# A change to a kernel

A Trainium2 kernel in Tile. Each change is traced through the code before it is run; then its result is given, and at the end why.

## The inputs

From the reference program:

~~~python
D_MODEL = 1024
BATCH = 1
SEQ = 512
DEPTH = 2
CHUNK = 64
Q_BLOCK = 128
D_MIX = D_MODEL
SSD_WIDTH = D_MIX // 2
SSD_HEAD_DIM = 64
SSD_HEADS = SSD_WIDTH // SSD_HEAD_DIM
SSD_GROUPS = 2
SSD_HPG = SSD_HEADS // SSD_GROUPS
SSD_STATE = 128
SSD_CONV = 4
SSD_CONV_DIM = SSD_WIDTH + 2 * SSD_GROUPS * SSD_STATE
SSD_IN = SSD_WIDTH + SSD_CONV_DIM + SSD_HEADS
FOX_WIDTH = D_MIX // 4
FOX_HEAD_DIM = 64
FOX_HEADS = FOX_WIDTH // FOX_HEAD_DIM
FOX_IN = 3 * FOX_WIDTH + FOX_HEADS
SCONV_WIDTH = D_MIX - SSD_WIDTH - FOX_WIDTH
SCONV_K = 3
SCONV_IN = 3 * SCONV_WIDTH
D_IN_PROJ = SSD_IN + FOX_IN + SCONV_IN
D_FF = 2816
ALPHA = (2 * DEPTH) ** 0.25
BETA = (8 * DEPTH) ** -0.25
LN_EPS = 1e-5
RMS_EPS = 1e-5
N_SUB = 3
kernel_name = "hybrid_ssd_fox_shortconv_macaron_deepnorm_adaln"
_first_inputs = setup_inputs
_narrow_inputs = setup_inputs
~~~

The reference program's inputs, by name, type and shape:

~~~text
x: float32 [1, 512, 1024]
c: float32 [1, 1024]
ln_in_g: float32 [1024]
ln_in_b: float32 [1024]
ada_w: float32 [2, 1024, 9216]
ada_b: float32 [2, 9216]
ffn1_w_in: float32 [2, 1024, 5632]
ffn1_w_out: float32 [2, 2816, 1024]
mix_w_in: float32 [2, 1024, 3084]
mix_w_out: float32 [2, 1024, 1024]
ssd_conv_w: float32 [2, 4, 1024]
ssd_conv_b: float32 [2, 1024]
ssd_dt_bias: float32 [2, 8]
ssd_a_log: float32 [2, 8]
ssd_d: float32 [2, 8]
ssd_norm_g: float32 [2, 512]
fox_f_bias: float32 [2, 4]
sconv_w: float32 [2, 3, 256]
ffn2_w_in: float32 [2, 1024, 5632]
ffn2_w_out: float32 [2, 2816, 1024]
ln_g: float32 [2, 3, 1024]
ln_b: float32 [2, 3, 1024]
~~~

## The kernel

This version passes the check below. Parts that the changes do not touch are left out, as marked.

~~~python
from contextlib import ExitStack
import concourse.bass as bass
import concourse.tile as tile
from concourse import mybir
from concourse._compat import with_exitstack
from concourse.masks import make_identity
F32 = mybir.dt.float32
F32R = mybir.dt.float32r
BF16 = mybir.dt.bfloat16
AF = mybir.ActivationFunctionType
ALU = mybir.AluOpType
AX = mybir.AxisListType
P = 128
D = 1024
T = 512
NT = T // P
KD = D // P
DFF = 2816
NPAIR = DFF // 256
DEPTH = 2
ALPHA = (2 * DEPTH) ** 0.25
LN_EPS = 1e-5
RMS_EPS = 1e-5
NEG = -1.0e30
NLONG = 15
NTMP = 9
NW = 5
NRAW = 9
GROUPS = (range(0, 3), range(3, 6), range(6, 8), range(8, NPAIR))
POS = 1
BPOS = 2
TICK = object()
CR = (1.0, 0.7)
C_Z, C_XS, C_B, C_C, C_DT = 0, 512, 1024, 1280, 1536
C_Q, C_K, C_V, C_F = 1544, 1800, 2056, 2312
C_SB, C_SC, C_SX = 2316, 2572, 2828
class InOrder:
    def __init__(self, tc, eng):
        self.tc, self.eng, self.prev, self.on = tc, eng, None, False
    def __getattr__(self, name):
        f = getattr(self.eng, name)
        def call(*a, **k):
            ins = f(*a, **k)
            if self.on:
                if self.prev is not None:
                    issue_after(self.tc, ins, self.prev)
                self.prev = ins
            return ins
        return call
def issue_after(tc, ins, prev):
    tc.add_manual_dep(ins.ins, prev.ins.name,
                      mybir.DependencyInfo(mybir.DependencyClass.NoSync, mybir.DependencyReason.DATA),
                      reason="issue order")
@with_exitstack
def trunk(ctx, tc, x, c, ln_in_g, ln_in_b, ada_w, ada_b, ffn1_w_in, ffn1_w_out,
          mix_w_in, mix_w_out, ssd_conv_w, ssd_conv_b, ssd_dt_bias, ssd_a_log,
          ssd_d, ssd_norm_g, fox_f_bias, sconv_w, ffn2_w_in, ffn2_w_out,
          ln_g, ln_b, out):
    nc = tc.nc
    pool, sp = nc.gpsimd, nc.sync
    pe, dve, act = (InOrder(tc, e) for e in (nc.tensor, nc.vector, nc.scalar))
    const = ctx.enter_context(tc.tile_pool(name="const", bufs=1))
    rawp = ctx.enter_context(tc.tile_pool(name="rawp", bufs=NRAW))
    sump = ctx.enter_context(tc.tile_pool(name="sump", bufs=6))
    whp = ctx.enter_context(tc.tile_pool(name="whp", bufs=NW))
    wlp = ctx.enter_context(tc.tile_pool(name="wlp", bufs=NW))
    lp = ctx.enter_context(tc.tile_pool(name="lp", bufs=NLONG))
    tp = ctx.enter_context(tc.tile_pool(name="tp", bufs=NTMP))
    hp = ctx.enter_context(tc.tile_pool(name="hp", bufs=1))
    sm = ctx.enter_context(tc.tile_pool(name="sm", bufs=3))
    psa = ctx.enter_context(tc.tile_pool(name="psa", bufs=8, space=bass.MemoryType.PSUM))
    def pa(shape, name):
        return psa.tile(shape, F32, tag="a", name=name)
    pb = pa
    def big(shape, dt, name):
        return sump.tile(shape, dt, tag="b", name=name)
    def raw4(shape, name, dt=F32):
        return rawp.tile(shape, dt, tag="q", name=name)
    def slot(shape, dt, name):
        return lp.tile(shape, dt, tag="s", name=name)
    def tmp(shape, name, dt=F32):
        return tp.tile(shape, dt, tag="t", name=name)
    def mm3(ps, lh, ll, rh, rl, first, last):
        pe.matmul(ps, ll, rh, start=first, stop=False)
        pe.matmul(ps, lh, rl, start=False, stop=False)
        mm_last[0] = pe.matmul(ps, lh, rh, start=False, stop=last)
    mm_last = [None]
    def after(ins, prev):
        if prev is not None:
            issue_after(tc, ins, prev)
    ident = const.tile([P, P], F32, name="ident")
    make_identity(nc, ident)
    ones = const.tile([P, P], F32, name="ones")
    pool.memset(ones, 1.0)
    mhalf = const.tile([P, 2], F32, name="mhalf")
    pool.memset(mhalf, -0.5)
    cT = const.tile([P, KD], F32, name="cT")
    xt = [const.tile([P, D], F32, name=f"x{t}") for t in range(NT)]
    def load_x(t):
        sp.dma_start(xt[t], x[0, t * P:(t + 1) * P, :])
    R_CW, R_CB, R_SW, R_NG, NROW = 72, 104, 112, 118, 122
    vT = [const.tile([P, NROW], F32, name=f"vT{l}") for l in range(DEPTH)]
    lnT = const.tile([P, 96], F32, name="lnT")
    firstT = const.tile([P, 32], F32, name="firstT")
    def rows_v(l):
        rows = slot([NROW, P], F32, f"rows{l}")
        act.dma_start(rows[0:72, :], ada_b[l].rearrange("(r p) -> r p", p=P))
        act.dma_start(rows[R_CW:R_CB, :], ssd_conv_w[l].rearrange("k (c p) -> (k c) p", p=P))
        act.dma_start(rows[R_CB:R_SW, :], ssd_conv_b[l].rearrange("(c p) -> c p", p=P))
        act.dma_start(rows[R_SW:R_NG, :], sconv_w[l].rearrange("k (c p) -> (k c) p", p=P))
        act.dma_start(rows[R_NG:NROW, :], ssd_norm_g[l].rearrange("(c p) -> c p", p=P))
        return rows
    def rows_ln():
        rows = slot([96, P], F32, "rowsl")
        act.dma_start(rows[0:48, :], ln_g.rearrange("l j (r p) -> (l j r) p", p=P))
        act.dma_start(rows[48:96, :], ln_b.rearrange("l j (r p) -> (l j r) p", p=P))
        return rows
    def rows_first():
        rows = slot([32, P], F32, "rowsf")
        sp.dma_start(rows[0:16, :], ada_b[0, 0:2 * D].rearrange("(r p) -> r p", p=P))
        sp.dma_start(rows[16:24, :], ln_in_g.rearrange("(r p) -> r p", p=P))
        sp.dma_start(rows[24:32, :], ln_in_b.rearrange("(r p) -> r p", p=P))
        return rows
    def columns(dst, rows):
        n = rows.shape[0]
        ps = pb([P, n], f"pv_{dst.tensor.name}")
        pe.transpose(ps, rows, ident[0:n, 0:n])
        dve.tensor_copy(dst, ps)
    identb = const.tile([P, P], BF16, name="identb")
    onesr = const.tile([P, P], F32R, name="onesr")
    upper = const.tile([P, P], F32, name="upper")
    slowr = const.tile([P, P], F32R, name="slowr")
    slow = const.tile([P, P], F32, name="slow")
    qb = const.tile([P, 2, 2, P], F32R, name="qb")
    negmb = const.tile([P, P], BF16, name="negmb")
    sgn12 = const.tile([P, 12], F32, name="sgn12")
    def masks():
        dve.tensor_copy(identb, ident)
        dve.tensor_copy(onesr, ones)
        pool.affine_select(upper, ones, pattern=[[1, P]], compare_op=ALU.is_ge, fill=0.0,
                           base=0, channel_multiplier=-1)
        pool.affine_select(slow, ones, pattern=[[-1, P]], compare_op=ALU.is_gt, fill=0.0,
                           base=0, channel_multiplier=1)
        dve.tensor_copy(slowr, slow)
        negm = tmp([P, P], "negm")
        pool.memset(negm, 0.0)
        for p in range(2):
            dve.tensor_copy(qb[:, :, p, :], negm[:, 0:2].unsqueeze(2).to_broadcast([P, 2, P]))
            for o in (64 - 64 * p, 96 - 64 * p):
                e = ident[o:o + 4, o:o + 4].rearrange("a (j p) -> a j p", p=2)[:, :, p]
                dve.tensor_copy(qb[o:o + 4, :, p, :], e.unsqueeze(2).to_broadcast([4, 2, P]))
        pool.affine_select(negm, negm, pattern=[[-1, P]], compare_op=ALU.is_ge, fill=NEG,
                           base=0, channel_multiplier=1)
        dve.tensor_copy(negmb, negm)
        pool.memset(sgn12[:, 0:4], -1.0)
        pool.memset(sgn12[:, 4:12], 1.0)
    bias12, na12, dbc = [], [], []
    def small_loads(l):
        b = const.tile([P, 12], F32, name=f"bias12{l}")
        sp.dma_start(b[:, 0:4], fox_f_bias[l].partition_broadcast(P))
        sp.dma_start(b[:, 4:12], ssd_dt_bias[l].partition_broadcast(P))
        bias12.append(b)
        na = const.tile([P, 12], F32, name=f"na12{l}")
        sp.dma_start(na[:, 4:12], ssd_a_log[l].partition_broadcast(P))
        pool.memset(na[:, 0:4], -1.0)
        na12.append(na)
        d = const.tile([P, 8], F32, name=f"dbc{l}")
        sp.dma_start(d, ssd_d[l].partition_broadcast(P))
        dbc.append(d)
    def neg_a():
        for na in na12:
            e = act.activation(na[:, 4:12], na[:, 4:12], AF.Exp)
            after(e, act_last[0])
            act_last[0] = e
            dve.tensor_scalar(na[:, 4:12], na[:, 4:12], -1.0, None, op0=ALU.mult)
    gates = {}
    aff = {}
    modA = [None] * 7
    modB = [None] * 7
    ln_done = [None]
    def ada_acc(l, col):
        w = ada_w[l].rearrange("(p k) f -> p k f", k=KD)
        acc = None
        for k in range(KD):
            raw = raw4([P, D], f"ra{l}_{col}_{k}")
            sp.dma_start(raw, w[:, k, col:col + D])
            act.activation(raw, raw, AF.Copy, scale=cT[:, k:k + 1])
            if k == 0:
                acc = raw
            else:
                pool.dma_start(acc, raw, accum_op=ALU.add)
            yield acc
        yield TICK
        yield acc
    def acc_split(acc):
        parts = []
        los = raw4([P, 2, 512], "gl", F32R)
        for h in range(2):
            hi, lo = tmp([P, 512], "gh", F32R), los[:, h]
            a = acc[:, h * 512:(h + 1) * 512]
            act.activation(hi, a, AF.Copy)
            dve.tensor_tensor(lo, a, hi.bitcast(F32), ALU.subtract)
            parts.append((hi, lo))
        return parts
    def acc_sum(ps, hi, lo):
        pe.matmul(ps, onesr, hi, start=True, stop=False)
        pe.matmul(ps, onesr, lo, start=False, stop=True)
    def new_mod(s):
        modA[s] = const.tile([P, KD], F32, name=f"modA{s}")
        modB[s] = const.tile([P, KD], F32, name=f"modB{s}")
    def mod_finish(s, a, b, psc, pss):
        l, j = divmod(s, 3)
        if s == 0:
            shift, scale, g, be = (firstT[:, r + a:r + b] for r in (0, 8, 16, 24))
        else:
            r = j * 24
            shift, scale = vT[l][:, r + a:r + b], vT[l][:, r + 8 + a:r + 8 + b]
            r = 8 * (s - 1)
            g, be = lnT[:, r + a:r + b], lnT[:, 48 + r + a:48 + r + b]
        sc, sh = modA[s][:, a:b], modB[s][:, a:b]
        mt = sm.tile([P, KD], F32, tag="mtmp", name="mtmp", bufs=2)[:, a:b]
        dve.scalar_tensor_tensor(sc, psc, 1.0, scale, op0=ALU.add, op1=ALU.add)
        dve.tensor_tensor(sh, pss, shift, ALU.add)
        dve.tensor_tensor(mt, sc, be, ALU.mult)
        dve.tensor_tensor(sh, sh, mt, ALU.add)
        dve.tensor_tensor(sc, sc, g, ALU.mult)
    def ada_ss(s):
        l, j = divmod(s, 3)
        new_mod(s)
        pres = []
        for which in (1, 0):
            acc = None
            for a in ada_acc(l, (j * 3 + which) * D):
                acc = acc if a is TICK else a
                yield a
            sums = sm.tile([P, KD], F32, tag=f"sums{which}", name=f"sums{which}", bufs=1)
            parts = acc_split(acc)
            yield TICK
            for h in range(2):
                ps = pb([P, 4, P], f"pm{s}_{which}_{h}")
                acc_sum(ps, *parts[h])
                dg = tmp([P, 4, P], "dg")
                dve.tensor_tensor(dg, ps, ident[:, None, :].to_broadcast([P, 4, P]), ALU.mult)
                dve.tensor_reduce(sums[:, h * 4:h * 4 + 4], dg, axis=AX.X, op=ALU.add)
            pres.append(sums)
        mod_finish(s, 0, KD, *pres)
    FIRST = ((0, 4), (4, 3), (7, 1))
    def ada_first(part, which):
        w = ada_w[0].rearrange("(p k) f -> p k f", k=KD)
        kk, nk = FIRST[part]
        n, nb = nk * P, ((2, 2), (1, 2), (8, 8))[part][which]
        c0 = which * D + kk * P
        raws = []
        for k in range(0, KD, nb):
            if part == 1 and which == 0:
                raw = slot([P, nb, n], F32, f"rf{part}_{which}_{k}")
            elif part > 0:
                raw = big([P, nb, n], F32, f"rf{part}_{which}_{k}")
            else:
                raw = (wlp, whp)[which].tile([P, nb, n], F32, tag=("wl", "wh")[which], name=f"rf{part}_{which}_{k}")
            sp.dma_start(raw, w[:, k:k + nb, c0:c0 + n])
            raws += [raw[:, i, :] for i in range(nb)]
        return raws
    def sum_first(part, raws):
        n = FIRST[part][1] * P
        acc = [None, None]
        for which in (1, 0):
            r = raws[(1 - which) * KD:(2 - which) * KD]
            a = acc[which] = tmp([P, n], f"af{part}_{which}")
            for k in range(KD):
                if k == 0:
                    dve.tensor_scalar(a, r[0], cT[:, 0:1], None, op0=ALU.mult)
                else:
                    dve.scalar_tensor_tensor(a, r[k], cT[:, k:k + 1], a, op0=ALU.mult, op1=ALU.add)
                yield acc
    def mod_first(part, acc):
        kk, nk = FIRST[part]
        ps = pb([P, 2, nk], f"pmf{part}")
        for which in (1, 0):
            for j in range(nk):
                pe.matmul(ps[:, which, j:j + 1], acc[which][:, j * P:(j + 1) * P], ones[:, 0:1],
                          start=True, stop=True)
        return lambda: mod_finish(0, kk, kk + nk, ps[:, 1], ps[:, 0])
    def ada_gate(s):
        l, j = divmod(s, 3)
        col = (j * 3 + 2) * D
        gate = [slot([P, 512], F32, f"gate{s}_{h}") for h in range(2)]
        for h in range(2):
            sp.dma_start(gate[h], ada_b[l, col + h * 512:col + h * 512 + 512].partition_broadcast(P))
        acc = None
        for a in ada_acc(l, col):
            acc = acc if a is TICK else a
            yield a
        parts = acc_split(acc)
        yield TICK
        for h in range(2):
            ps = pb([P, 512], f"pg{s}_{h}")
            acc_sum(ps, *parts[h])
            dve.tensor_tensor(gate[h], ps, gate[h], ALU.add)
        gates[s] = gate
    def ln_vectors(s):
        g, b = (ln_in_g, ln_in_b) if s == 0 else (ln_g[(s - 1) // 3, (s - 1) % 3], ln_b[(s - 1) // 3, (s - 1) % 3])
        for n, v in (("g", g), ("b", b)):
            for h in range(2):
                a = slot([P, 512], F32, f"ln{n}{s}_{h}")
                act.dma_start(a, v[h * 512:(h + 1) * 512].partition_broadcast(P))
                aff[s, n, h] = a
    pending = []
    credit = [0.0, 0.0]
    urgent = [False]
    def begin(*gens):
        pending.extend(gens)
        credit[0] = 0.0
        urgent[0] = True
        credit[1] = len(pending) and CR[0] if len(gens) > 2 else CR[1]
    def tick():
        credit[0] += 1.0 if urgent[0] else credit[1]
        while pending and credit[0] >= 1:
            try:
                if next(pending[0]) is TICK:
                    break
                credit[0] -= 1
            except StopIteration:
                pending.pop(0)
                urgent[0] = False
    def drain():
        while pending:
            try:
                next(pending[0])
            except StopIteration:
                pending.pop(0)
    def load(w, c0, r0, k, n, name):
        v = raw4([P, 1024], "r" + name)[:, :k * n].rearrange("p (k f) -> p k f", f=n)
        sp.dma_start(v, rows_of(w, c0, r0, k, n))
        return v
    def rows_of(w, c0, r0, k, n):
        return w[r0:r0 + k * P, c0:c0 + n].rearrange("(k p) f -> p k f", p=P)
    last = [None]
    def split(v, name, prev=None):
        a, b = v.shape[1], v.shape[2]
        wh = whp.tile([P, 1024], F32R, tag="wh", name="h" + name)[:, :a * b].rearrange("p (a b) -> p a b", b=b)
        wl = wlp.tile([P, 1024], F32R, tag="wl", name="l" + name)[:, :a * b].rearrange("p (a b) -> p a b", b=b)
        after(act.activation(wh, v, AF.Copy), last[0])
        after(dve.tensor_tensor(wl, v, wh.bitcast(F32), ALU.subtract), prev)
        return wh, wl
    def cols_unit(w, c0, name, prev=None):
        return [split(load(w, c0, h * 512, 4, 256, f"{name}_{h}"), f"{name}_{h}", prev) for h in range(2)]
    def rows_unit(w, r0, c0, nk, name, prev=None):
        return [split(load(w, c0, r0 + j * 256, 2, 512, f"{name}_{j}"), f"{name}_{j}", prev) for j in range(nk // 2)]
    hT = [None, None]
    def new_hT(s):
        hT[0] = hp.tile([P, KD, T], F32R, tag="hh", name=f"hh{s}")
        hT[1] = hp.tile([P, KD, T], F32R, tag="hl", name=f"hl{s}")
    def ln_stat(t, h, st, piece=None):
        n = 2 * 512 // st.shape[1]
        for i in range(h * 512 // n, (h + 1) * 512 // n):
            if piece is None or i % 2 == piece:
                dve.bn_stats(st[:, i, :], xt[t][:, i * n:(i + 1) * n])
    def new_st(t, n=2):
        return sm.tile([P, n, 6], F32, tag=f"st{t}", name=f"st{t}", bufs=1)
    def ln_mr(st):
        mv = sm.tile([P, 2], F32, tag="mv", name="mv")
        dve.bn_aggr(mv, st)
        ve = sm.tile([P, 1], F32, tag="ve", name="ve")
        dve.tensor_scalar(ve, mv[:, 1:2], LN_EPS, None, op0=ALU.add)
        rs = sm.tile([P, 1], F32, tag="rs", name="rs")
        pool.tensor_tensor(rs, ve, mhalf[:, 0:1], ALU.pow)
        return mv[:, 0:1], rs
    def finish(t, st):
        mu, rs = ln_mr(st)
        prev = None
        for h in range(2):
            hs = slice(h * 512, (h + 1) * 512)
            xh = xt[t][:, hs]
            after(dve.scalar_tensor_tensor(xh, xh, mu, aff[6, "g", h], op0=ALU.subtract, op1=ALU.mult), prev)
            prev = dve.scalar_tensor_tensor(xh, xh, rs, aff[6, "b", h], op0=ALU.mult, op1=ALU.add)
            sp.dma_start(out[0, t * P:(t + 1) * P, hs], xh)
    def ln_norm(t, st):
        mu, rs = ln_mr(st)
        dve.tensor_scalar(xt[t], xt[t], mu, rs, op0=ALU.subtract, op1=ALU.mult)
    last_tile = [None]
    hf32 = [None] * NT
    def modulate(s, t, prev=None):
        ts = slice(t * P, (t + 1) * P)
        if s % 3 != 1:
# ... lines 386 to 401 left out
    def transpose_first(kk):
        ps = pb([P, T], f"ptr0_{kk}")
        for t in range(NT):
            pe.transpose(ps[:, t * P:(t + 1) * P], xt[t][:, kk * P:(kk + 1) * P], ident)
        return ps
    def modulate_first(kk, ps):
        if kk % 2 == 0:
            hf32[kk // 2] = raw4([P, 2, T], f"hf0_{kk}")
        hf = hf32[kk // 2][:, kk % 2, :]
        act.activation(hf, ps, AF.Identity, scale=modA[0][:, kk:kk + 1], bias=modB[0][:, kk:kk + 1])
        act_last[0] = act.activation(hT[0][:, kk, :], hf, AF.Copy)
        yield
        ln_done[0] = dve.tensor_tensor(hT[1][:, kk, :], hf, hT[0][:, kk, :].bitcast(F32), ALU.subtract)
    H2 = T // 2
    def input_sums(s):
        lo4, hi4 = slice(0, 4), slice(4, 8)
        left, right = slice(0, H2), slice(H2, T)
        ops = {"11": (hT[0][:, lo4, left], hT[1][:, lo4, left]),
               "21": (hT[0][:, hi4, left], hT[1][:, hi4, left]),
               "22": (hT[0][:, hi4, right], hT[1][:, hi4, right]),
               "t4": (hT[0][:, lo4, right], hT[1][:, lo4, right])}
        for n in ("t3", "t1", "t2"):
            ops[n] = tuple(big([P, 4, H2], F32R, f"{n}{p}{s}") for p in "hl")
        def block(i, j, a):
            if s == 0:
                return hf32[2 * i + a][:, :, j * H2:(j + 1) * H2]
            return hf32[2 * j + a][:, 4 * i:4 * i + 4, :]
        def piece(v, a):
            return v[:, 2 * a:2 * a + 2, :] if s == 0 else v[:, :, a * P:(a + 1) * P]
        shape = [P, 2, H2] if s == 0 else [P, 4, P]
        made = {}
        for n in ("t3", "t1", "t2", "t4"):
            for a in range(2):
                f = made[n, a] = tmp(shape, f"f{n}{s}_{a}")
                if n == "t3":
                    dve.tensor_tensor(f, block(1, 1, a), block(0, 1, a), ALU.subtract)
                elif n == "t1":
                    dve.tensor_tensor(f, block(0, 0, a), block(0, 1, a), ALU.subtract)
                else:
                    of, b = (("t1", block(1, 1, a)), ("t2", block(1, 0, a)))[n == "t4"]
                    dve.scalar_tensor_tensor(f, made[of, a], -1.0, b, op0=ALU.mult, op1=ALU.subtract)
                hi, lo = (piece(v, a) for v in ops[n])
                act.activation(hi, f, AF.Copy)
                dve.tensor_tensor(lo, f, hi.bitcast(F32), ALU.subtract)
        return ops
    act_last = [None]
    st0 = [new_st(t) for t in range(NT)]
    def ln_in(t):
        ln_stat(t, 0, st0[t])
        yield
        ln_stat(t, 1, st0[t])
        mu, rs = ln_mr(st0[t])
        yield
        nb = sm.tile([P, 1], F32, tag="nb", name="nb")
        dve.scalar_tensor_tensor(nb, mu, -1.0, rs, op0=ALU.mult, op1=ALU.mult)
        act.activation(xt[t], xt[t], AF.Identity, scale=rs, bias=nb)
        yield
    def start():
# ... lines 460 to 470 left out
        def load_w(which):
            c0 = (0, DFF, 256)[which]
            return [load(ffn1_w_in[0], c0, h * 512, 4, 256, f"{names[which]}_{h}") for h in range(2 - which // 2)]
# ... lines 474 to 479 left out
        sums = [sum_first(part, r) for part, r in enumerate(raws)]
        acc = [None] * len(FIRST)
        def go(part, n):
            for _ in range(n):
                acc[part] = next(sums[part])
        units, banks, trs = [[], [], []], [], {}
        def lo(which, h):
            units[which].append(split(v[which][h], f"{names[which]}_{h}"))
        def mod(kk, *between):
            m = modulate_first(kk, trs[kk])
            next(m)
            for f in between:
                f()
            for _ in m:
                pass
        def products(k, whiches=(0, 1)):
            for which in whiches:
                for j in range(2):
                    wh, wl = (w[:, k % 4, j * P:(j + 1) * P] for w in units[which][k // 4])
                    mm3(banks[which][j], wh, wl, hT[0][:, k, :], hT[1][:, k, :], k == 0, k == KD - 1)
        def transposes(*kks):
            for kk in kks:
                trs[kk] = transpose_first(kk)
        go(0, 16)
        fin = mod_first(0, acc[0])
        lns = [ln_in(t) for t in range(NT)]
        order = [(0, 2), (1, 1), (0, 1), (1, 1), (2, 1), (1, 1)]
        for t, n in order:
            for _ in range(n):
                next(lns[t])
        columns(firstT, rf)
        order = [(2, 1), (3, 1), (2, 1), (3, 1)]
        for t, n in order:
            for _ in range(n):
                next(lns[t])
        fin()
        next(lns[3])
        for which in range(2):
            banks.append([pa([P, T], f"pf0_0_{which}_{j}") for j in range(2)])
        transposes(0, 1, 2)
        go(1, 4)
# ... lines 521 to 539 left out
        go(1, 8)
        fin = mod_first(1, acc[1])
        products(3, (1,))
        go(2, 4)
# ... lines 544 to 551 left out
        go(2, 5)
        fin = mod_first(2, acc[2])
        fin()
        products(6)
# ... lines 556 to 558 left out
        for e in (pe, dve, act):
            e.on = False
        last[0] = act_last[0]
        return banks, (v[2][0], units[2][0])
    def x_affine(s):
        ln_vectors(s)
        for t in range(NT):
            for h in range(2):
                xh = xt[t][:, h * 512:(h + 1) * 512]
                dve.tensor_tensor(xh, xh, aff[s, "g", h], ALU.mult)
                dve.tensor_tensor(xh, xh, aff[s, "b", h], ALU.add)
            yield
    def fold(s, ps, t, h, first, half, a=0, b=512):
        hs = slice(h * 512 + a, h * 512 + b)
        gy = tmp([P, 512], "gy")[:, a:b]
        ps, gate = ps[:, a:b], gates[s][h][:, a:b]
        if half:
            dve.scalar_tensor_tensor(gy, ps, -0.5, gate, op0=ALU.mult, op1=ALU.mult)
        else:
            dve.tensor_tensor(gy, ps, gate, ALU.mult)
        if first:
            dve.scalar_tensor_tensor(xt[t][:, hs], xt[t][:, hs], ALPHA, gy,
                                     op0=ALU.mult, op1=ALU.add)
        else:
            dve.tensor_tensor(xt[t][:, hs], xt[t][:, hs], gy, ALU.add)
    def by_token(ah, al):
        return lambda t: (ah[:, t * P:(t + 1) * P], al[:, t * P:(t + 1) * P])
    def ffn(s, w_in, w_out):
        affine = x_affine(s)
        ops = {}
        def whole(jp):
            if s > 0:
                units, banks = [], []
                for which in range(2):
                    units.append(cols_unit(w_in, which * DFF + jp * 256, f"i{s}_{jp}_{which}"))
                    banks.append([pa([P, T], f"pf{s}_{jp}_{which}_{j}") for j in range(2)])
                    tick()
                order = [(a, a + H2, j, which) for a in (0, H2) for which in range(2) for j in range(2)]
                for i, (a, b, j, which) in enumerate(order):
                    for k in range(KD):
                        wh, wl = (w[:, k % 4, j * P:(j + 1) * P] for w in units[which][k // 4])
                        mm3(banks[which][j][:, a:b], wh, wl, hT[0][:, k, a:b], hT[1][:, k, a:b], k == 0, k == KD - 1)
                    if i == POS:
                        last_tile[0](mm_last[0])
            else:
                banks = first_banks
            out = []
            for j in range(2):
                sg = tmp([P, T], "sg")
                act.activation(sg, banks[0][j], AF.Silu)
                dve.scalar_tensor_tensor(sg, sg, -1.0, banks[1][j], op0=ALU.mult, op1=ALU.mult)
                ah = slot([P, T], F32R, f"ah{s}_{jp}_{j}")
                al = slot([P, T], F32R, f"al{s}_{jp}_{j}")
                act_last[0] = act.activation(ah, sg, AF.Copy)
                dve.tensor_tensor(al, sg, ah.bitcast(F32), ALU.subtract)
                out.append(by_token(ah, al))
            return out
        def seven(jp):
            c0, name = jp * 256, f"i{s}_{jp}"
            early = (s, jp) == (0, 1)
            a11 = next_unit[0] if early else load(w_in, c0, 0, 4, 256, name + "a")
            a12 = load(w_in, c0, 512, 4, 256, name + "b")
            s3 = load(w_in, DFF + c0, 0, 4, 256, name + "c")
            pool.dma_start(s3, rows_of(w_in, c0, 0, 4, 256), accum_op=ALU.add)
            s1 = load(w_in, DFF + c0, 0, 4, 256, name + "d")
            pool.dma_start(s1, rows_of(w_in, DFF + c0, 512, 4, 256), accum_op=ALU.add)
            a22 = load(w_in, DFF + c0, 512, 4, 256, name + "e")
            def product(ps, w, n, first):
                wh, wl = w
                rh, rl = ops[n]
                for j in range(2):
                    js = slice(j * P, (j + 1) * P)
                    for k in range(4):
                        i = (j, k)
                        for x, y, st in ((wl, rh, first and i == (0, 0)), (wh, rl, False)):
                            pe.matmul(ps[:, j, :], x[:, k, js], y[:, k, :], start=st, stop=False,
                                      skip_group_check=True)
                        pe.matmul(ps[:, j, :], wh[:, k, js], rh[:, k, :], start=False, stop=i == (1, 3),
                                  skip_group_check=True)
            px, py, pw = (pa([P, 2, H2], f"p{n}{s}_{jp}") for n in "xyw")
            halves = [None, None]
            def store(th, f):
                ah = slot([P, 2, H2], F32R, f"ah{s}_{jp}_{th}")
                al = slot([P, 2, H2], F32R, f"al{s}_{jp}_{th}")
                act.activation(ah, f, AF.Copy)
                dve.tensor_tensor(al, f, ah.bitcast(F32), ALU.subtract)
                halves[th] = ah, al
            product(px, next_unit[1] if early else split(a11, name + "a"), "11", True)
            u1 = tmp([P, 2, H2], "u1")
            act.activation(u1, px, AF.Copy)
            yield
            product(py, split(a12, name + "b"), "21", True)
            dve.tensor_tensor(u1, u1, py, ALU.add)
            act.activation(u1, u1, AF.Silu)
            yield
            product(pw, split(s3, name + "c"), "t3", True)
            yield
            s2 = raw4([P, 4, 256], "s" + name)
            dve.tensor_tensor(s2, s1, a11, ALU.add)
            product(px, split(s2, name + "f"), "t2", False)
            u2 = tmp([P, 2, H2], "u2")
            act.activation(u2, px, AF.Copy)
            yield
            product(px, split(s1, name + "d"), "t1", False)
            u4 = tmp([P, 2, H2], "u4")
            act.activation(u4, px, AF.Copy)
            dve.tensor_tensor(u4, u4, pw, ALU.add)
            yield
            dve.tensor_tensor(s2, s2, a12, ALU.add)
            product(px, split(s2, name + "g"), "22", False)
            sg = tmp([P, 2, H2], "sg")
            act.activation(sg, px, AF.Silu)
            dve.tensor_tensor(u4, u4, sg, ALU.mult)
            store(1, u4)
            yield
            product(pw, split(a22, name + "e"), "t4", False)
            dve.tensor_tensor(u2, u2, pw, ALU.add)
            dve.tensor_tensor(u2, u2, u1, ALU.mult)
            store(0, u2)
            for j in range(2):
                acts.append(lambda t, j=j: tuple(v[:, j, (t % 2) * P:(t % 2 + 1) * P] for v in halves[t // 2]))
            yield
        for gi, grp in enumerate(GROUPS):
            acts = []
            prev = None
            for jp in grp:
                if jp == 0:
                    acts += whole(jp)
                    ops.update(input_sums(s))
                    if s == 0:
                        masks()
                        rows = [(vT[0], rows_v(0)), (vT[1], rows_v(1)), (lnT, rows_ln())]
                        small_loads(0)
                        small_loads(1)
                    continue
                cur = seven(jp)
                for g in (cur, prev, cur, prev, cur, prev, cur) if prev else (cur,) * 4:
                    next(g)
                    tick()
                if gi == 0:
                    next(affine)
                    next(affine)
                if s == 0 and jp == 3:
                    for r in rows:
                        columns(*r)
                    neg_a()
                prev = cur
            for _ in range(3):
                next(prev)
            last = grp is GROUPS[-1]
            if last and s == 5:
                ln_vectors(6)
            out_proj(s, w_out, grp[0] * 256, acts, True, gi == 0, last, 2)
    def out_proj(s, w_out, r0, acts, half, first, last, head):
        n = len(acts)
        end = (s, NT - 1) if s == 5 and last else None
        st = [new_st(t, 4 if end == (s, t) else 2) for t in range(NT)] if last else None
        if last and s < 5:
            new_hT(s + 1)
        ws, banks = [[], []], [None, None]
        def weights(h, a):
            for wh, wl in rows_unit(w_out, r0 + a * P, h * 512, 2, f"o{s}_{r0}_{h}_{a}"):
                ws[h] += [(wh[:, k, :], wl[:, k, :]) for k in range(2)]
            if a % 4 == 0:
                tick()
        def go(h, ks, ps, t, a=0, b=512):
            for k in ks:
                mm3(ps[:, a:b], *acts[k](t), *(w[:, a:b] for w in ws[h][k]), k == 0, k == n - 1)
        def bank(h, t):
            return pa([P, 512], f"po{s}_{r0}_{h}_{t}")
        if not last:
            for h in range(2):
                for a in range(0, n, 2):
# ... lines 732 to 750 left out
        for t in range(NT):
            for h in range(head == n, 2):
                if h == 1 and end == (s, t):
                    for piece in range(2):
                        a, b = piece * 256, piece * 256 + 256
                        ps = pa([P, 512], f"po{s}_last{piece}")
                        go(h, range(n), ps, t, a, b)
                        fold(s, ps, t, h, first, half, a, b)
                        ln_stat(t, h, st[t], piece)
                    continue
                ps = bank(1, t) if h == 1 else banks[0][t]
                go(h, range(head * (h == 0), n), ps, t)
                fold(s, ps, t, h, first, half)
# ... lines 764 to 772 left out
        if s < 5:
            last_tile[0] = lambda prev: modulate(s + 1, NT - 1, prev=prev)
    def mixer(s, l):
        w_in, w_out = mix_w_in[l], mix_w_out[l]
        def feat(c0, name, epi, halves=False, between=None):
            us = cols_unit(w_in, c0, name)
            banks = [pa([P, T], f"pj{name}_{j}") for j in range(2)]
            for (a, b) in (((0, 256), (256, 512)) if halves else ((0, 512),)):
                for j in range(2):
                    for k in range(KD):
                        wh, wl = (w[:, k % 4, j * P:(j + 1) * P] for w in us[k // 4])
                        mm3(banks[j][:, a:b], wh, wl, hT[0][:, k, a:b], hT[1][:, k, a:b], k == 0, k == KD - 1)
                    if between is not None and (a > 0) * 2 + j == BPOS:
                        between(mm_last[0])
            for j in range(2):
                epi(j, banks[j])
        v_l = vT[l]
        def conv_silu(ci, dst):
            pair = big([P, 2, T], F32, f"cv{s}_{ci}")
            def epi(j, ps):
                cc = ci + j
                w = lambda k: v_l[:, R_CW + k * 8 + cc:R_CW + k * 8 + cc + 1]
                acc = pair[:, j, :]
                act.activation(acc, ps, AF.Identity, scale=w(3), bias=v_l[:, R_CB + cc:R_CB + cc + 1])
                for sh in (1, 2, 3):
                    dve.scalar_tensor_tensor(acc[:, sh:], ps[:, :T - sh], w(3 - sh), acc[:, sh:],
                                             op0=ALU.mult, op1=ALU.add)
                silus.append(act.activation(acc, acc, AF.Silu))
                after(silus[-1], exp_done)
                dst[cc] = acc
            return epi
        xbc = {}
        silus = []
        v0 = sm.tile([P, NT, 12], F32, tag="v0", name="v0", bufs=1)
        us = []
        VU = ((0, 3), (3, 3), (6, 2))
        for u, (k0, nk) in enumerate(VU):
            v = raw4([P, 1024], f"rm{s}v{u}")[:, :nk * 268].rearrange("p (k f) -> p k f", f=268)
            rs = slice(k0 * P, (k0 + nk) * P)
# ... lines 812 to 828 left out
        def s48(name):
            return sm.tile([P, NT, 12], F32, tag=name, name=name, bufs=1)
        def b48(v):
            return v[:, None, :].to_broadcast([P, NT, 12])
# ... lines 833 to 835 left out
        act.activation(ee, av, AF.Exp, scale=-1.0)
# ... lines 837 to 846 left out
        a12 = s48("a12")
# ... lines 848 to 852 left out
        def decays(prev):
# ... lines 854 to 859 left out
            edec = sm.tile([P, 3, NT, 8], F32, tag="edec", name="edec", bufs=1)
# ... lines 861 to 879 left out
        affine = x_affine(s)
# ... lines 881 to 982 left out
        def ssd_out(i):
            y = xd[i].rearrange("p h d -> p (h d)")
            dve.tensor_tensor(y, y, zs[i], ALU.mult)
            ss = sm.tile([P, 2], F32, tag="ss", name="ss")
# ... lines 987 to 991 left out
            rs = sm.tile([P, 2], F32, tag="rs2", name="rs2")
# ... lines 993 to 1010 left out
        def q_epi(j, ps):
            for u in range(2):
                act.activation(qT[u][:, j, :], ps[:, u * 256:(u + 1) * 256], AF.Copy, scale=0.125)
        def k_epi(j, ps):
            for p in range(2):
                h = 2 * j + p
                mine, other = slice(64 * p, 64 * p + 64), slice(64 - 64 * p, 128 - 64 * p)
                kab = raw4([P, 2, T], f"kab{s}_{h}", F32R)
                a = kA[h] = kab[:, 0, :]
                b = kB[h] = kab[:, 1, :]
                act.activation(a[mine], ps[mine], AF.Copy)
                act.activation(a[other], ps[mine], AF.Copy)
                act.activation(b[other], ncf[other].bitcast(F32), AF.Copy)
                dve.tensor_tensor(b[mine], ps[mine], a[mine].bitcast(F32), ALU.subtract)
        fT = []
        def attn(i):
            n = (i + 1) * P
            pso = pb([P, 2, P], f"pfo{s}_{i}")
            probs = [None] * 4
            qa = tmp([P, 2, 2, P], f"qa{s}_{i}", F32R)
            q = qT[i // 2][:, :, (i % 2) * P:(i % 2 + 1) * P]
            for p in range(2):
                mine, other = slice(64 * p, 64 * p + 64), slice(64 - 64 * p, 128 - 64 * p)
                act.activation(qa[mine, :, p, :], q[mine], AF.Copy)
                act.activation(qb[mine, :, p, :], q[mine], AF.Copy)
                dve.tensor_tensor(qa[other, :, p, :], q[mine], qa[mine, :, p, :].bitcast(F32), ALU.subtract)
            def scores(h):
                m = max(n, 256)
                ps = pb([P, T], f"pS{s}_{i}_{h}")
                pe.matmul(ps[:, :m], qa[:, h // 2, h % 2, :], kA[h][:, :m], start=True, stop=False)
                pe.matmul(ps[:, :m], qb[:, h // 2, h % 2, :], kB[h][:, :m], start=False, stop=False)
                pe.matmul(ps[:, i * P:n], identb, negmb, start=False, stop=True)
                mx = sm.tile([P, 1], F32, tag="mx", name="mx")
                dve.reduce_max(mx, ps[:, :n], axis=AX.X)
                dve.tensor_scalar(mx, mx, -1.0, None, op0=ALU.mult)
                prob = tmp([P, T], "prob")
                sum_ = sm.tile([P, 1], F32, tag="sme", name="sme")
# ... lines 1048 to 1051 left out
            def values(h):
                pr, o = h // 2, (h % 2) * 64
                ps = pb([P, NT, P], f"pPT{s}_{i}_{h}")
                for j in range(i + 1):
                    pe.transpose(ps[:, j, :], probs[h][:, j * P:(j + 1) * P], ident)
                ptt = tmp([P, NT, P], "ptt")
                act.activation(ptt[:, :i + 1, :], ps[:, :i + 1, :], AF.Copy)
                for j in range(i + 1):
                    pe.matmul(pso[o:o + 64, pr, :], vv[j // 2][:, j % 2, h * 64:(h + 1) * 64],
                              ptt[:, j, :], start=j == 0, stop=j == i)
# ... lines 1062 to 1067 left out
            fh, fl = fhl[:, 0], fhl[:, 1]
            act.activation(fh, pso, AF.Copy)
            dve.tensor_tensor(fl, pso, fh.bitcast(F32), ALU.subtract)
            fT.append((fh, fl))
        cS, uS, gT = [], [], []
        def c_epi(j, ps):
            t_ = slot([P, T], F32, f"sc{s}_{j}")
            act.activation(t_, ps, AF.Copy)
            cS.append(t_)
        def x_epi(j, ps):
            u = cS[j]
            dve.tensor_tensor(u, ps, u, ALU.mult)
            w = lambda k: v_l[:, R_SW + 2 * k + j:R_SW + 2 * k + j + 1]
            a = slot([P, T], F32, f"su{s}_{j}")
            dve.tensor_scalar(a, u, w(2), None, op0=ALU.mult)
            for sh in (1, 2):
                dve.scalar_tensor_tensor(a[:, sh:], u[:, :T - sh], w(2 - sh), a[:, sh:],
                                         op0=ALU.mult, op1=ALU.add)
            uS.append(a)
        def b_epi(j, ps):
            a = uS[j]
            dve.tensor_tensor(a, ps, a, ALU.mult)
            gh = slot([P, T], F32R, f"gh{s}_{j}")
            gl = slot([P, T], F32R, f"gl{s}_{j}")
            act.activation(gh, a, AF.Copy)
            dve.tensor_tensor(gl, a, gh.bitcast(F32), ALU.subtract)
            gT.append((gh, gl))
# ... lines 1095 to 1108 left out
        attn(0)
        ssd_out(0)
        feat(C_SC, f"m{s}sc", c_epi)
        attn(1)
        ssd_out(1)
        feat(C_SX, f"m{s}sx", x_epi)
        attn(2)
        ssd_out(2)
        feat(C_SB, f"m{s}sb", b_epi)
        attn(3)
        ssd_out(3)
        acts = [(lambda t, k=k: (yT[t][0][:, k, :], yT[t][1][:, k, :])) for k in range(4)]
        acts += [(lambda t, k=k: (fT[t][0][:, k, :], fT[t][1][:, k, :])) for k in range(2)]
        acts += [by_token(*g) for g in gT]
        out_proj(s, w_out, 0, acts, False, True, True, len(acts))
    first_banks, next_unit = start()
    for s in range(6):
        l, j = divmod(s, 3)
        if j == 0:
            begin(ada_gate(s), ada_ss(s + 1), ada_gate(s + 1), ada_ss(s + 2))
            ffn(s, ffn1_w_in[l], ffn1_w_out[l])
        elif j == 1:
            mixer(s, l)
        else:
            begin(ada_gate(s), *([ada_ss(s + 1)] if s < 5 else []))
            ffn(s, ffn2_w_in[l], ffn2_w_out[l])
_INS = ['x', 'c', 'ln_in_g', 'ln_in_b', 'ada_w', 'ada_b', 'ffn1_w_in', 'ffn1_w_out',
        'mix_w_in', 'mix_w_out', 'ssd_conv_w', 'ssd_conv_b', 'ssd_dt_bias', 'ssd_a_log',
        'ssd_d', 'ssd_norm_g', 'fox_f_bias', 'sconv_w', 'ffn2_w_in', 'ffn2_w_out',
        'ln_g', 'ln_b']
_OUTS = [((1, 512, 1024), 'float32')]
def kernel(**inputs):
    import numpy as _np
    import concourse.bacc as _bacc
    import concourse.tile as _tile
    from concourse import mybir as _mybir
    from concourse.bass_utils import run_bass_kernel_spmd as _run
    nc = _bacc.Bacc("TRN2", target_bir_lowering=False, num_devices=1)
    arrays, args = {}, []
    for name in _INS:
        a = _np.ascontiguousarray(inputs[name])
        arrays[f"in_{name}_dram"] = a
        args.append(nc.dram_tensor(f"in_{name}_dram", a.shape, _mybir.dt.from_np(a.dtype), kind="ExternalInput").ap())
    for i, (shape, dtype) in enumerate(_OUTS):
        dt = _mybir.dt.from_np(_np.dtype(dtype))
        args.append(nc.dram_tensor(f"out_{i}_dram", shape, dt, kind="ExternalOutput").ap())
    with _tile.TileContext(nc) as tc:
        trunk(tc, *args)
    r = _run(nc, [arrays], core_ids=[0])
    got = tuple(r.results[0][f"out_{i}_dram"] for i in range(len(_OUTS)))
    return got[0]
~~~

## The check

Each version is built for the chip and then run in the instruction-level simulator with its race detector on. The run must end, and the outputs must be finite and agree with the reference within bounds. A version can fail by a data race, a semaphore race, a deadlock, NaN or inf, wrong values, a read of memory that it has not written, or a refusal by the build. The simulator fills memory that was never written with NaN and refuses most reads of bytes that still belong to an earlier tile. Tile gives a tile its slot at its first write; tiles of one tag take their slots in the order in which the code first writes them, while other ready work may be reordered; a deadlock over slots is found when the kernel is built.

## Change 1, to the kernel above

~~~diff
--- before.py
+++ after.py
@@ -68,10 +68,16 @@
     tp = ctx.enter_context(tc.tile_pool(name="tp", bufs=NTMP))
     hp = ctx.enter_context(tc.tile_pool(name="hp", bufs=1))
     sm = ctx.enter_context(tc.tile_pool(name="sm", bufs=3))
-    psa = ctx.enter_context(tc.tile_pool(name="psa", bufs=8, space=bass.MemoryType.PSUM))
+    banks_of = ctx.enter_context(ExitStack())
+    psum = []
+    def new_psum(s, *bufs):
+        banks_of.close()
+        psum[:] = [banks_of.enter_context(tc.tile_pool(name=f"ps{s}{i}", bufs=n, space=bass.MemoryType.PSUM))
+                   for i, n in enumerate(bufs)]
     def pa(shape, name):
-        return psa.tile(shape, F32, tag="a", name=name)
-    pb = pa
+        return psum[0].tile(shape, F32, tag="a", name=name)
+    def pb(shape, name):
+        return psum[-1].tile(shape, F32, tag="a", name=name)
     def big(shape, dt, name):
         return sump.tile(shape, dt, tag="b", name=name)
     def raw4(shape, name, dt=F32):
@@ -180,18 +186,23 @@
     ln_done = [None]
     def ada_acc(l, col):
         w = ada_w[l].rearrange("(p k) f -> p k f", k=KD)
-        acc = None
-        for k in range(KD):
-            raw = raw4([P, D], f"ra{l}_{col}_{k}")
-            sp.dma_start(raw, w[:, k, col:col + D])
-            act.activation(raw, raw, AF.Copy, scale=cT[:, k:k + 1])
-            if k == 0:
-                acc = raw
-            else:
-                pool.dma_start(acc, raw, accum_op=ALU.add)
-            yield acc
+        acc, raw = [None, None], None
+        for k in range(KD + 1):
+            prev = raw
+            if k < KD:
+                raw = raw4([P, D], f"ra{l}_{col}_{k}")
+                sp.dma_start(raw, w[:, k, col:col + D])
+                act.activation(raw, raw, AF.Copy, scale=cT[:, k:k + 1])
+            i = (k - 1) % 2
+            if k > 2:
+                pool.dma_start(acc[i], prev, accum_op=ALU.add)
+            elif k > 0:
+                acc[i] = prev
+            yield acc[0]
         yield TICK
-        yield acc
+        pool.dma_start(acc[0], acc[1], accum_op=ALU.add)
+        yield TICK
+        yield acc[0]
     def acc_split(acc):
         parts = []
         los = raw4([P, 2, 512], "gl", F32R)
@@ -587,19 +598,25 @@
         affine = x_affine(s)
         ops = {}
         def whole(jp):
-            if s > 0:
+            if (s, jp) != (0, 0):
                 units, banks = [], []
                 for which in range(2):
-                    units.append(cols_unit(w_in, which * DFF + jp * 256, f"i{s}_{jp}_{which}"))
+                    if (s, jp, which) == (0, 1, 0):
+                        units.append([next_unit[1], split(load(w_in, jp * 256, 512, 4, 256, "i0_1_0_1"), "i0_1_0_1")])
+                    else:
+                        units.append(cols_unit(w_in, which * DFF + jp * 256, f"i{s}_{jp}_{which}"))
                     banks.append([pa([P, T], f"pf{s}_{jp}_{which}_{j}") for j in range(2)])
                     tick()
-                order = [(a, a + H2, j, which) for a in (0, H2) for which in range(2) for j in range(2)]
+                n = H2 if jp == 0 else T
+                order = [(a, a + n, j, which) for a in range(0, T, n) for which in range(2) for j in range(2)]
                 for i, (a, b, j, which) in enumerate(order):
                     for k in range(KD):
                         wh, wl = (w[:, k % 4, j * P:(j + 1) * P] for w in units[which][k // 4])
                         mm3(banks[which][j][:, a:b], wh, wl, hT[0][:, k, a:b], hT[1][:, k, a:b], k == 0, k == KD - 1)
-                    if i == POS:
+                    if jp == 0 and i == POS:
                         last_tile[0](mm_last[0])
+                    if i % 2:
+                        tick()
             else:
                 banks = first_banks
             out = []
@@ -615,8 +632,7 @@
             return out
         def seven(jp):
             c0, name = jp * 256, f"i{s}_{jp}"
-            early = (s, jp) == (0, 1)
-            a11 = next_unit[0] if early else load(w_in, c0, 0, 4, 256, name + "a")
+            a11 = load(w_in, c0, 0, 4, 256, name + "a")
             a12 = load(w_in, c0, 512, 4, 256, name + "b")
             s3 = load(w_in, DFF + c0, 0, 4, 256, name + "c")
             pool.dma_start(s3, rows_of(w_in, c0, 0, 4, 256), accum_op=ALU.add)
@@ -635,7 +651,7 @@
                                       skip_group_check=True)
                         pe.matmul(ps[:, j, :], wh[:, k, js], rh[:, k, :], start=False, stop=i == (1, 3),
                                   skip_group_check=True)
-            px, py, pw = (pa([P, 2, H2], f"p{n}{s}_{jp}") for n in "xyw")
+            px, py, pw = (pp([P, 2, H2], f"p{n}{s}_{jp}") for n, pp in (("x", pa), ("y", pb), ("w", pa)))
             halves = [None, None]
             def store(th, f):
                 ah = slot([P, 2, H2], F32R, f"ah{s}_{jp}_{th}")
@@ -643,35 +659,50 @@
                 act.activation(ah, f, AF.Copy)
                 dve.tensor_tensor(al, f, ah.bitcast(F32), ALU.subtract)
                 halves[th] = ah, al
-            product(px, next_unit[1] if early else split(a11, name + "a"), "11", True)
+            ready, sums = [], []
+            def prepare():
+                i = len(ready)
+                if i == 3:
+                    sums.append(raw4([P, 4, 256], "s" + name))
+                    dve.tensor_tensor(sums[0], s1, a11, ALU.add)
+                elif i == 5:
+                    dve.tensor_tensor(sums[0], sums[0], a12, ALU.add)
+                if i < 7:
+                    v = (a11, a12, s3, sums and sums[0], s1, sums and sums[0], a22)[i]
+                    ready.append(split(v, name + "abcfdge"[i]))
+            prepare()
+            prepare()
+            product(px, ready[0], "11", True)
             u1 = tmp([P, 2, H2], "u1")
             act.activation(u1, px, AF.Copy)
             yield
-            product(py, split(a12, name + "b"), "21", True)
+            prepare()
+            product(py, ready[1], "21", True)
             dve.tensor_tensor(u1, u1, py, ALU.add)
             act.activation(u1, u1, AF.Silu)
             yield
-            product(pw, split(s3, name + "c"), "t3", True)
+            prepare()
+            product(pw, ready[2], "t3", True)
             yield
-            s2 = raw4([P, 4, 256], "s" + name)
-            dve.tensor_tensor(s2, s1, a11, ALU.add)
-            product(px, split(s2, name + "f"), "t2", False)
+            prepare()
+            product(px, ready[3], "t2", False)
             u2 = tmp([P, 2, H2], "u2")
             act.activation(u2, px, AF.Copy)
             yield
-            product(px, split(s1, name + "d"), "t1", False)
+            prepare()
+            product(px, ready[4], "t1", False)
             u4 = tmp([P, 2, H2], "u4")
             act.activation(u4, px, AF.Copy)
             dve.tensor_tensor(u4, u4, pw, ALU.add)
             yield
-            dve.tensor_tensor(s2, s2, a12, ALU.add)
-            product(px, split(s2, name + "g"), "22", False)
+            prepare()
+            product(px, ready[5], "22", False)
             sg = tmp([P, 2, H2], "sg")
             act.activation(sg, px, AF.Silu)
             dve.tensor_tensor(u4, u4, sg, ALU.mult)
             store(1, u4)
             yield
-            product(pw, split(a22, name + "e"), "t4", False)
+            product(pw, ready[6], "t4", False)
             dve.tensor_tensor(u2, u2, pw, ALU.add)
             dve.tensor_tensor(u2, u2, u1, ALU.mult)
             store(0, u2)
@@ -682,10 +713,13 @@
             acts = []
             prev = None
             for jp in grp:
-                if jp == 0:
+                if jp < 2:
                     acts += whole(jp)
-                    ops.update(input_sums(s))
-                    if s == 0:
+                    if jp == 1:
+                        ops.update(input_sums(s))
+                    next(affine)
+                    next(affine)
+                    if s == 0 and jp == 0:
                         masks()
                         rows = [(vT[0], rows_v(0)), (vT[1], rows_v(1)), (lnT, rows_ln())]
                         small_loads(0)
@@ -695,9 +729,6 @@
                 for g in (cur, prev, cur, prev, cur, prev, cur) if prev else (cur,) * 4:
                     next(g)
                     tick()
-                if gi == 0:
-                    next(affine)
-                    next(affine)
                 if s == 0 and jp == 3:
                     for r in rows:
                         columns(*r)
@@ -710,6 +741,8 @@
                 ln_vectors(6)
             out_proj(s, w_out, grp[0] * 256, acts, True, gi == 0, last, 2)
     def out_proj(s, w_out, r0, acts, half, first, last, head):
+        while s not in gates:
+            tick()
         n = len(acts)
         end = (s, NT - 1) if s == 5 and last else None
         st = [new_st(t, 4 if end == (s, t) else 2) for t in range(NT)] if last else None
@@ -1121,16 +1154,19 @@
         acts += [(lambda t, k=k: (fT[t][0][:, k, :], fT[t][1][:, k, :])) for k in range(2)]
         acts += [by_token(*g) for g in gT]
         out_proj(s, w_out, 0, acts, False, True, True, len(acts))
+    new_psum(0, 8)
     first_banks, next_unit = start()
     for s in range(6):
         l, j = divmod(s, 3)
+        if s > 0:
+            new_psum(s, *((8,), (4, 4), (8,))[j])
         if j == 0:
-            begin(ada_gate(s), ada_ss(s + 1), ada_gate(s + 1), ada_ss(s + 2))
+            begin(*([ada_gate(0)] if s == 0 else []), ada_ss(s + 1), ada_gate(s + 1), ada_ss(s + 2))
             ffn(s, ffn1_w_in[l], ffn1_w_out[l])
         elif j == 1:
             mixer(s, l)
         else:
-            begin(ada_gate(s), *([ada_ss(s + 1)] if s < 5 else []))
+            begin(ada_gate(s), *([ada_ss(s + 1), ada_gate(s + 1)] if s < 5 else []))
             ffn(s, ffn2_w_in[l], ffn2_w_out[l])
 _INS = ['x', 'c', 'ln_in_g', 'ln_in_b', 'ada_w', 'ada_b', 'ffn1_w_in', 'ffn1_w_out',
         'mix_w_in', 'mix_w_out', 'ssd_conv_w', 'ssd_conv_b', 'ssd_dt_bias', 'ssd_a_log',
~~~

### Trace

1. Hunks in order.
   - PSUM pool `psa` (8 banks) becomes `banks_of`, reopened per sublayer; `pa` takes `psum[0]`, `pb` takes `psum[-1]`.
   - `ada_acc` keeps two accumulators in `rawp`, with a delayed accumulate and one more `TICK`.
   - `whole` also serves jp 1, reuses `next_unit[1]`, and gets more ticks.
   - `seven` drops `early`, takes `py` from `pb`, and splits its weights one product ahead (`wh`/`wl`, `rawp`).
   - The group loop handles `jp < 2` with `whole`, and moves `input_sums` and `affine`.
   - `out_proj` ticks until its gate exists.
   - The driver opens PSUM pools (8), (4,4), (8), and begins `ada_gate(s + 1)` at j == 2.

2. `ada_acc` indices. k=0 loads raw0 and yields None. k=1 has i=0, so `acc[0]` = raw0. k=2 has i=1, so `acc[1]` = raw1. k=3 has i=0 and adds raw2 to `acc[0]`. k=8 has i=1 and adds raw7 to `acc[1]`. Finally `pool.dma_start(acc[0], acc[1], accum_op=ALU.add)` joins them. All eight terms are counted once. The first None is overwritten in the callers by later yields, and both end with `acc[0]`. The Trainium skill says an accumulating DMA must wait for earlier accesses of the same bytes. Here each accumulate names its tiles, so the framework orders it on `acc[i]` and `prev`. Accumulate stays on the gpsimd queue, as the hardware requires.

3. Does `while s not in gates: tick()` end? For s=0, `ada_gate(0)` heads the queue. Gate 1 comes from s=0, gate 2 from s=2, gate 3 from s=2, gate 4 from s=3 and gate 5 from s=5. None is missing, even though `ada_gate(s)` is dropped at s=3. Ticks before the first `out_proj` at s=0 are 2 + 2 in `whole(1)` and 4 in `seven(2)`, giving 8. The generator needs 9 yields, two TICKs, an acc and a TICK, so it finishes on tick 13; the loop supplies the remaining five. Without the loop `gates[0]` would be a missing key; with it the fold finds its tile.

4. `hT` content. `input_sums` writes "t4" over `hT[..][:, lo4, right]`. `whole(1)` reads full `hT[0][:, k, a:b]`, so it has to precede that write. The code places `ops.update(input_sums(s))` after `acts += whole(jp)` for jp == 1. `seven` first runs at jp 2, after `ops` is filled. `hf32` stays live across `whole(1)`.

5. `whole` accumulation. For jp 0, s > 0, n=256: a=0 for four banks, then a=256. The start flag clears the whole bank's bits, but each left half is complete by then. For jp 1, n=512: one group per bank of 512 fp32 columns, exactly 2 KiB. `last_tile` is guarded by `jp == 0`, so the last tile is modulated once.
   For (0,1,0) the first half is `next_unit[1]`, the split of columns 256 onward, rows 0 to 511 (`c0 = (0, DFF, 256)[which]`); the added load takes rows 512 onward at column 256. These match. The `wh` ring holds four of five.

6. `prepare` sequence. Two calls come before product 0, then one each before products 1 to 5: seven in total. Sources are a11, a12, s3, s2, s1, s2, a22, against products 11, 21, t3, t2, t1, 22, t4. Index 3 makes s1 + a11; index 5 adds a12 in place, after index 3's split has read it (tracked as write after read). The values are as before.

7. `wh` slots under interleaving. cur and prev each run one split ahead, so about three or four of five are outstanding at once; each is freed by an earlier product. After `for _ in range(3): next(prev)` all seven are consumed before `out_proj`.

8. `rawp`, 9 slots. When cur starts, prev holds a12, s2 and a22 (3), and ada holds two accumulators (2). Cur's a11, a12, s3 and s1 fill the rest; a22 waits. Can it be freed without a22? prev's sixth `prepare` adds a12 and splits s2. It needs only a `wh` slot, the fourth, so a12 is released and a22 loads. By cur's third step prev's raws are gone. Cur's own s2 plus four remaining raws, two accumulators and a transient fit. During `whole(1)`, `hf32` 4 + ada 4 leaves one for loads, which splits empty.

9. `lp`, 15 slots. Group 0 at s=0: 12 act tiles, 3 `rows` held until jp 3, and gate 2 make 17. The same 17 arises in the passing code, so what resolves it? `store(1, ..)` precedes `store(0, ..)`, and `halves[1]` serves only t = 2, 3. The last two tiles can wait while those tokens' products finish and release `halves[1]`. Before, jp 1 and jp 2 offered four such tiles; now only jp 2 does, with two. The need is two (`ah`, `al` of th 0), so it just closes, provided the products for t = 2, 3 can go ahead of t = 0, 1.
   The loop deciding that is partly left out in `out_proj`. `wh` does not block: units for the first acts free on all tokens. `ada_gate(1)` is not begun by then.
   At s=2, gates 2 and 3 with 12 acts make 16, a shortfall of one. Gates 0 and 1 already met that in the last group at s=0.

10. `affine`: two `next` after jp 0 and two after jp 1 make the four tiles before the first fold. At jp 0 with s > 0 the last tile has already been modulated inside `whole(0)`, so `xt[3]` is read before it is rescaled.

11. PSUM pools. `banks_of.close()` happens only between sublayers. Does any bank cross? `ada_ss` and `ada_gate` allocate after their last `yield`; `last_tile` is a closure that runs later (its `modulate` is left out). `first_banks` live in the pool opened before `start`, and s=0 reopens nothing. At ffn, `psum[0]` is `psum[-1]`, 8 banks.
    In the mixer `pa` has 4: `feat` takes two, and the four `bank(0, t)` fit. `pb` has 4: `pso`, a score and a transposed tile are at most a few. `ssd_state`, `ssd_y` and `z_proj` are left out, so their bank counts stay open.

12. Weighing. No printed line yields a wrong value, an unwritten read or an illegal operand. The riskiest new point is the slot budget: group 0 at s=0, closed exactly by the release of jp 2's `halves[1]`, and the 4 + 4 split in the mixer, whose users are partly unseen. A build-time deadlock would be the first failure if either is one slot short. The forecast is a pass, with deadlock as the main alternative.

Verdict before the run: it passes the check (chance of passing: 73 in 100).

### Result

The version passed the check. It also gave the right result on a Trainium2 chip.

## Why change 1 passed

A near version deadlocked:

~~~text
DeadlockException: Deadlock detected!
Tile ah0_2_0_1135 (needed by I-1137, InstActivation from kernel.py::43) is waiting for a slot of tag 's' of pool 'lp' (bufs=15); all of that tag's slots are held by ah0_0_0_515, ah0_0_1_522, ah0_1_0_993, ah0_1_1_926, ah0_2_1_1101, al0_0_0_516, al0_0_1_523, al0_1_0_994, al0_1_1_927, al0_2_1_1102, gate0_0_653, gate0_1_654, rows0_583, rows1_589, rowsl_595.
Tile po0_0_1_0_1297 (needed by I-1301, InstMatmult from kernel.py::43) is waiting for a slot of tag 'a' of pool 'psa' (bufs=4); all of that tag's slots are held by po0_0_0_0_1183, po0_0_0_1_1184, po0_0_0_2_1185, po0_0_0_3_1186.
[cut]
~~~

From that version to this one (the hunks that bear on the fault; 8 others are left out):

~~~diff
--- before.py
+++ after.py
@@ -69,10 +69,14 @@
     hp = ctx.enter_context(tc.tile_pool(name="hp", bufs=1))
     sm = ctx.enter_context(tc.tile_pool(name="sm", bufs=3))
-    psa = ctx.enter_context(tc.tile_pool(name="psa", bufs=4, space=bass.MemoryType.PSUM))
-    psb = ctx.enter_context(tc.tile_pool(name="psb", bufs=4, space=bass.MemoryType.PSUM))
+    banks_of = ctx.enter_context(ExitStack())
+    psum = []
+    def new_psum(s, *bufs):
+        banks_of.close()
+        psum[:] = [banks_of.enter_context(tc.tile_pool(name=f"ps{s}{i}", bufs=n, space=bass.MemoryType.PSUM))
+                   for i, n in enumerate(bufs)]
     def pa(shape, name):
-        return psa.tile(shape, F32, tag="a", name=name)
+        return psum[0].tile(shape, F32, tag="a", name=name)
     def pb(shape, name):
-        return psb.tile(shape, F32, tag="b", name=name)
+        return psum[-1].tile(shape, F32, tag="a", name=name)
     def big(shape, dt, name):
         return sump.tile(shape, dt, tag="b", name=name)
@@ -1129,14 +1155,17 @@
         acts += [by_token(*g) for g in gT]
         out_proj(s, w_out, 0, acts, False, True, True, len(acts))
+    new_psum(0, 8)
     first_banks, next_unit = start()
     for s in range(6):
         l, j = divmod(s, 3)
+        if s > 0:
+            new_psum(s, *((8,), (4, 4), (8,))[j])
         if j == 0:
-            begin(ada_gate(s), ada_ss(s + 1), ada_gate(s + 1), ada_ss(s + 2))
+            begin(*([ada_gate(0)] if s == 0 else []), ada_ss(s + 1), ada_gate(s + 1), ada_ss(s + 2))
             ffn(s, ffn1_w_in[l], ffn1_w_out[l])
         elif j == 1:
             mixer(s, l)
         else:
-            begin(ada_gate(s), *([ada_ss(s + 1)] if s < 5 else []))
+            begin(ada_gate(s), *([ada_ss(s + 1), ada_gate(s + 1)] if s < 5 else []))
             ffn(s, ffn2_w_in[l], ffn2_w_out[l])
 _INS = ['x', 'c', 'ln_in_g', 'ln_in_b', 'ada_w', 'ada_b', 'ffn1_w_in', 'ffn1_w_out',
~~~

The tight place is group 0's `out_proj` at s=0. Twelve `ah`/`al` tiles, two `gate0` tiles and three `rows` tiles make 17 for the 15 slots of `lp`, and the rows stay until jp 3. The near version's message shows the same state: fifteen held, and `ah0_2_0` waiting.

A slot frees only when every product reading its tile is done, for both column halves. There `pa` had `bufs=4`. `po0_0_0_0` to `po0_0_0_3` held all four banks, so `po0_0_1_0` had none and no h=1 product could start. Tokens 0 and 1 need `ah0_2_0`. Likely tokens 2 and 3 could not hand back their banks either, because `gy` tiles of tag "t" are first written in code order.

`new_psum(0, 8)`, and `(8,)` for the later ffn sublayers, give `pa` eight banks, room for four h=0 and four h=1 outputs. The h=1 products of acts already stored then run and release `lp` slots. The kernel before the change had `bufs=8` in one pool, which protected the same 17-tile demand. The rule comes from the slot-at-first-write statement and the message. `out_proj` is partly left out, so the fine order is likely. The near version gave no program.

The trace in hindsight. Step 9 decided it: it found 17 tiles against 15 slots and the early products as the way out, but never said that those need h=1 banks. Step 11 counted "8 banks" without tying them to it.

Step 9's "it just closes" and step 12's "closed exactly by the release of jp 2's `halves[1]`" are false: with eight banks the eight tiles of `whole(0)` and `whole(1)` can also free, once their products for all tokens and both halves are done.

Step 11's "allocate after their last `yield`" is false for `ada_ss`: the banks of which = 1 are allocated before the yields of which = 0.

Steps 9 and 11 leaned on left-out lines. The pass settles the mixer's 4 + 4 doubt and the `lp` doubts for the build.

To carry over. When a change splits or resizes a PSUM pool, check whether output banks held by unfinished products keep the other column half from starting, since those unstarted products may be the only readers whose completion frees the operand slots a later tile awaits.
